# A change to a kernel

A Trainium2 kernel in raw Bass. Each change is traced through the code before it is run; then its result is given, and at the end why.

## The inputs

From the reference program:

~~~python
D_MODEL = 2048
BATCH = 1
SEQ = 256
DEPTH = 1
PLE_DIM = 256
D_FF = 5632
EPS = 1e-6
MLA_HEADS = 8
QK_NOPE = 128
QK_ROPE = 64
QK_HEAD = QK_NOPE + QK_ROPE
V_HEAD = 128
Q_LORA = 512
KV_LORA = 256
ROPE_BASE = 10000.0
Q_BLOCK = 128
MLA_OUT = MLA_HEADS * V_HEAD
MLA_IN = Q_LORA + KV_LORA + QK_ROPE
RWKV_HEAD = 64
RWKV_HEADS = 16
RWKV_DIM = RWKV_HEADS * RWKV_HEAD
DECAY_LORA = 64
AAA_LORA = 64
GATE_LORA = 128
GN_EPS = 64e-5
RWKV_IN = 3 * RWKV_DIM + DECAY_LORA + AAA_LORA + GATE_LORA
D_MIX = MLA_OUT + RWKV_DIM
D_IN = MLA_IN + RWKV_IN
kernel_name = "hymba_mla_rwkv7_macaron_ple"
~~~

The reference program's inputs, by name, type and shape:

~~~text
x: float32 [1, 256, 2048]
p: float32 [1, 1, 256, 256]
norm_ffn1: float32 [1, 2048]
w1_gate: float32 [1, 2048, 5632]
w1_up: float32 [1, 2048, 5632]
w1_down: float32 [1, 5632, 2048]
norm_mix: float32 [1, 2048]
w_in: float32 [1, 2048, 4160]
q_a_norm: float32 [1, 512]
w_q_b: float32 [1, 512, 1536]
kv_a_norm: float32 [1, 256]
w_kv_b: float32 [1, 256, 2048]
q_norm: float32 [1, 192]
k_norm: float32 [1, 192]
mu_shift: float32 [1, 3328]
w0: float32 [1, 1024]
w_w2: float32 [1, 64, 1024]
a0: float32 [1, 1024]
w_a2: float32 [1, 64, 1024]
w_g2: float32 [1, 128, 1024]
k_k: float32 [1, 1024]
k_a: float32 [1, 1024]
r_k: float32 [1, 16, 64]
ln_x_w: float32 [1, 1024]
ln_x_b: float32 [1, 1024]
w_out: float32 [1, 2048, 2048]
norm_ffn2: float32 [1, 2048]
w2_gate: float32 [1, 2048, 5632]
w2_up: float32 [1, 2048, 5632]
w2_down: float32 [1, 5632, 2048]
norm_ple: float32 [1, 2048]
w_ple_gate: float32 [1, 2048, 2048]
w_ple_proj: float32 [1, 256, 2048]
~~~

## The kernel

This version passes the check below. Parts that the changes do not touch are left out, as marked.

~~~python
from contextlib import ExitStack
import numpy as np
import concourse.bass as bass
from concourse import mybir
F32 = mybir.dt.float32
F32R = mybir.dt.float32r
U32 = mybir.dt.uint32
ALU = mybir.AluOpType
ACT = mybir.ActivationFunctionType
X_AXIS = mybir.AxisListType.X
P = 128
SEQ, D, FF, PLE = 256, 2048, 5632, 256
TT = SEQ // P
# ... lines 14 to 19 left out
RH, RN = 16, 64
# ... lines 21 to 25 left out
CHUNK = 64
NCHUNK = SEQ // CHUNK
# ... lines 28 to 53 left out
def constant_table():
    s, t = np.arange(P)[:, None], np.arange(P)[None, :]
    same = (s // CHUNK) == (t // CHUNK)
    cs, ct = s % CHUNK, np.arange(CHUNK)[None, :]
    rate = -np.exp(-0.5)
    parts = {
        "ident": s == t,
        "cum_in": rate * (same & (s <= t)),
        "cum_ex": rate * (same & (s < t)),
        "cum_all": rate * ((s // CHUNK) == np.arange(2)[None, :]),
# ... lines 64 to 70 stand in the diff
    }
    freq = (1.0 / (10000.0 ** (np.arange(0, ROPE, 2, dtype=np.float32) / np.float32(ROPE)))).astype(np.float32)
    ang = np.arange(SEQ, dtype=np.float32)[:, None] * freq[None, :]
    for name, f in (("cos", np.cos), ("sin", np.sin)):
        parts[name] = f(ang).astype(np.float32).reshape(TT, P, HALF).transpose(1, 0, 2).reshape(P, TT * HALF)
    for l in LEVELS:
        odd = np.array([c for c in range(CHUNK) if (c // l) % 2])
        even = np.array([c for c in range(CHUNK) if not (c // l) % 2])
# ... lines 79 to 84 left out
def hybrid_layer(nc, table, w, out):
    where = constant_table()[1]
    ctx = ExitStack()
    with ctx:
# ... lines 89 to 95 left out
        def sb(name, shape, dt=F32, at=None):
            if at is None:
                at = base[0]
                base[0] += -(-size(shape) // 64) * 64
                assert base[0] <= limit, (name, base[0] - limit)
            return nc.alloc_sbuf_tensor_at(name, shape, dt, offset=at)
# ... lines 102 to 119 left out
        def const(name):
            a, n = where[name]
            return con[:, a:a + n]
# ... lines 123 to 168 left out
        B_ = sb("B_", [P, TT, 256])
        Kd = sb("Kd", [P, TT, 256])
        R_ = sb("R_", [P, TT, 256])
        vv = sb("vv", [P, TT, 256])
# ... lines 173 to 175 left out
        ART = sb("ART", [P, 2, TT, 2, P])
        BT = sb("BT", [P, 2, SEQ])
        KT = sb("KT", [P, 2, SEQ])
        X = sb("X", [P, 8, CHUNK], at=HT)
        Q = sb("Q", [P, 8, CHUNK], at=HT + 4096)
# ... lines 181 to 197 stand in the diff
        base[0] = WHI0
        zz = sb("zz", [P, TT, 3, 256])
        pv3 = sb("pv3", [P, TT, 3, 256])
        gc = sb("gc", [P, 6, 256])
# ... lines 202 to 212 left out
        PS = ctx.enter_context(nc.psum_tensor("PS", [P, 8, COLS], F32))
        ident = const("ident")
        def sem(name):
            return ctx.enter_context(nc.semaphore(name))
        gain_loaded, ident_loaded, gains_loaded, con_loaded = map(
            sem, ("gain_loaded", "ident_loaded", "gains_loaded", "con_loaded"))
        x_loaded = [sem(f"x_loaded{q}") for q in range(4)]
        first_hi_ready, first_lo_ready, table_loaded = map(sem, ("first_hi_ready", "first_lo_ready", "table_loaded"))
        raw_loaded = [sem(f"raw_loaded{k}") for k in range(RAW)]
        hi_ready, lo_ready, block_used = map(sem, ("hi_ready", "lo_ready", "block_used"))
        gains_turned, banks_read = sem("gains_turned"), sem("banks_read")
        xT_turned, xT_hi_ready, xT_ready = map(sem, ("xT_turned", "xT_hi_ready", "xT_ready"))
        squares, var_ready, rstd_ready = sem("squares"), sem("var_ready"), sem("rstd_ready")
        qk_var, qk_rstd = sem("qk_var"), sem("qk_rstd")
        silu_ready, h_ready, h_turned, hT_hi_ready, hT_ready = map(
            sem, ("silu_ready", "h_ready", "h_turned", "hT_hi_ready", "hT_ready"))
        vec, pool_chain, zero_row = sem("vec"), sem("pool_chain"), sem("zero_row")
        z_evac, lora_stored, zero_stored = sem("z_evac"), sem("lora_stored"), sem("zero_stored")
        z_stored = [sem(f"z_stored{k}") for k in range(2)]
        lora_loaded, gqk_loaded = sem("lora_loaded"), sem("gqk_loaded")
        lora_mixed, lora_curved, lora_turned, lora_ready = map(sem, ("lora_mixed", "lora_curved", "lora_turned", "lora_ready"))
        lat_squares, lat_turned, lat_hi, lat_ready = map(sem, ("lat_squares", "lat_turned", "lat_hi", "lat_ready"))
        q_evac, kv_evac, q_squares, q_summed, k_squares = map(sem, ("q_evac", "kv_evac", "q_squares", "q_summed", "k_squares"))
        qkn_ready, v4_ready, qk_turned, qT_ready, kT_ready = map(sem, ("qkn_ready", "v4_ready", "qk_turned", "qT_ready", "kT_ready"))
        scored, neg_max, exps, probs_ready, probs_turned, kn_ready = map(
            sem, ("scored", "neg_max", "exps", "probs_ready", "probs_turned", "kn_ready"))
        PT_a, PT_v, attended, head_hi, heads_out = map(sem, ("PT_a", "PT_v", "attended", "head_hi", "heads_out"))
        group_loaded, norm_loaded, lora_out, gates_ready, exps_ready = map(
            sem, ("group_loaded", "norm_loaded", "lora_out", "gates_ready", "exps_ready"))
# ... lines 242 to 255 stand in the diff
        block = ctx.enter_context(nc.Block())
        def f32(t):
            return t.bitcast(F32)
        READ_FFN1, READ_OUT, READ_FFN2 = 2, 2 + 4 * NFF, 6 + 4 * NFF
        def load_block(sp, n, src, it=0):
# ... lines 261 to 265 left out
        def split_hi(act, n, it=0):
# ... lines 267 to 272 left out
            nc.scalar.activation(whi[:, n % WHI, 0:wd], raw[:, n % RAW, 0:wd], ACT.Copy).then_inc(hi_ready, 1)
        def split_lo(dve, n, it=0):
# ... lines 275 to 280 left out
            nc.vector.tensor_tensor(wlo[:, n % WLO, 0:wd], raw[:, n % RAW, 0:wd], f32(whi[:, n % WHI, 0:wd]),
                                    ALU.subtract).then_inc(lo_ready, 1)
# ... lines 283 to 311 left out
        def xT_parts_hi(act, k, units):
            for u in units:
                act.wait_ge(xT_turned, 8 * k + u + 1)
                for j in range(2):
                    kt = 2 * u + j
                    ins = nc.scalar.activation(xT_hi[:, kt, :], PS[:, turn_bank(k, u), j * SEQ:(j + 1) * SEQ], ACT.Copy,
                                               scale=gains[:, 16 * k + kt:16 * k + kt + 1])
# ... lines 319 to 372 left out
        def pe_ffn(pe, f, B):
# ... lines 374 to 382 left out
            if f == 0:
# ... lines 384 to 386 left out
                nc.tensor.transpose(PS[:, 7, 0:70], gain_rows[:, :], ident[0:70, 0:70]).then_inc(gains_turned, 1)
# ... lines 388 to 398 left out
        def hT_part_hi(act, f, i, it=0, dst=None, b=6):
            act.wait_ge(h_turned, NFF * f + i + 1 + it)
            nc.scalar.activation((dst or hT_hi)[:, :, :].rearrange("p (b j) s -> p b (j s)", b=2), PS[:, b:b + 2, :],
                                 ACT.Copy).then_inc(hT_hi_ready, 1)
        def act_start(act):
            nc.scalar.activation(gate_step[:, 2:3], gains[:, 0:1], ACT.Copy).then_inc(table_loaded, 1)
            xT_parts_hi(act, 0, (0, 1))
            act.wait_ge(raw_loaded[0], 16)
            for c, done in ((slice(0, BLK // 2), first_hi_ready), (slice(BLK // 2, BLK), hi_ready)):
                nc.scalar.activation(whi[:, 0, c], raw[:, 0, c], ACT.Copy).then_inc(done, 1)
# ... lines 409 to 450 left out
        def hT_part_lo(dve, f, i, it=0, dst=None, hi=None, b=6):
            dve.wait_ge(hT_hi_ready, NFF * f + i + 1 + it)
            nc.vector.tensor_tensor((dst or hT_lo)[:, :, :].rearrange("p (b j) s -> p b (j s)", b=2), PS[:, b:b + 2, :],
                                    f32((hi or hT_hi)[:, :, :]).rearrange("p (b j) s -> p b (j s)", b=2),
                                    ALU.subtract).then_inc(hT_ready, 1)
# ... lines 456 to 462 left out
        def dve_start(dve):
            xT_parts_lo(dve, 0, (0, 1))
            for c, begun, done in ((slice(0, BLK // 2), first_hi_ready, first_lo_ready), (slice(BLK // 2, BLK), hi_ready, lo_ready)):
                dve.wait_ge(begun, 1)
                nc.vector.tensor_tensor(wlo[:, 0, c], raw[:, 0, c], f32(whi[:, 0, c]), ALU.subtract).then_inc(done, 1)
# ... lines 468 to 565 left out
        def act_w_in(act):
            xT_parts_hi(act, 1, (4, 5))
            for s in range(4 * NEARLY):
# ... lines 569 to 588 left out
                if s == 25:
                    act.wait_ge(lat_turned, 1)
                    for kt in range(6):
                        dst = hT_hi[:, kt, :] if kt < 4 else kvT_hi[:, kt - 4, :]
                        ins = nc.scalar.activation(dst, PS[:, kt // 2, (kt % 2) * SEQ:(kt % 2 + 1) * SEQ], ACT.Copy,
                                                   scale=gains[:, 64 + kt:65 + kt])
# ... lines 595 to 606 left out
            for half in range(2):
                act.wait_ge(block_used, KVB + half + 1)
                for g in range(2):
                    for t in range(TT):
                        c = (2 * half + g) * COLS
                        ins = nc.scalar.activation(kv[:, t, c:c + COLS], PS[:, 4 * half + 2 * g + t, :], ACT.Copy,
                                                   scale=rstd[:, 10 + t:11 + t])
# ... lines 614 to 662 left out
        def dve_w_in(dve):
            xT_parts_lo(dve, 1, (4, 5))
            for s in range(4 * NEARLY):
# ... lines 666 to 672 left out
                if s == 9:
# ... lines 674 to 677 left out
                    nc.vector.tensor_tensor(zl[:, :, :], zl[:, :, :], pl[:, :, :], ALU.add).then_inc(lora_mixed, 1)
# ... lines 679 to 704 left out
            nc.vector.tensor_scalar(ssq[:, 0, :, :], ssq[:, 0, :, :], 1.0 / QK, EPS, ALU.mult, ALU.add).then_inc(qk_var, 1)
# ... lines 706 to 714 left out
            nc.vector.tensor_scalar(ssq[:, 1, :, :], ssq[:, 1, :, :], 1.0 / QK, EPS, ALU.mult, ALU.add).then_inc(qk_var, 1)
# ... lines 716 to 732 left out
        def pe_mla(pe):
            for it in range(HEADS // 4):
# ... lines 735 to 737 left out
                for side, src in ((0, qn), (1, kn)):
                    pe.wait_ge(qkn_ready, 2 * it + side + 1)
                    if it and side == 0:
                        pe.wait_ge(heads_out, it)
# ... lines 742 to 778 left out
        def act_mla(act):
            for it in range(HEADS // 4):
                if it:
                    act.wait_ge(attended, it)
                nc.scalar.activation(v4[:, :, :, :],
                                     kv[:, :, :].rearrange("p t (h d) -> p t h d", h=HEADS)[:, :, slice(4 * it, 4 * it + 4), NOPE:],
                                     ACT.Copy).then_inc(v4_ready, 1)
                act.wait_ge(qk_turned, 2 * it + 1)
                nc.scalar.activation(qT[:, :, :].rearrange("p (b j) s -> p b (j s)", b=2), PS[:, 0:2, :], ACT.Copy).then_inc(qT_ready, 1)
                nc.scalar.activation(qrT[0:ROPE, :, :].rearrange("p (b j) s -> p b (j s)", b=2), PS[0:ROPE, 2:4, :], ACT.Copy).then_inc(qT_ready, 1)
# ... lines 789 to 794 left out
                for k in (0, 2):
                    act.wait_ge(probs_turned, 3 * it + k + 1)
                    nc.scalar.activation(PT[:, k, :, :], PS[:, 4 + k, :].rearrange("p (h s) -> p h s", h=4), ACT.Copy).then_inc(PT_a, 1)
                act.wait_ge(attended, it + 1)
                nc.scalar.activation(xT_hi[:, slice(4 * it, 4 * it + 4), :], PS[:, 0:2, :].rearrange("p b (j s) -> p (b j) s", j=2),
                                     ACT.Copy).then_inc(head_hi, 1)
        def dve_mla(dve, front):
            for it in range(HEADS // 4):
# ... lines 803 to 825 left out
                nc.vector.tensor_tensor(xT_lo[:, slice(4 * it, 4 * it + 4), :], PS[:, 0:2, :].rearrange("p b (j s) -> p (b j) s", j=2),
                                        hi, ALU.subtract).then_inc(heads_out, 1)
        GROUPS = RH // 4
        def pool_aux(pool):
# ... lines 830 to 842 left out
            pool.dma_start(mul[:, :], w["mu_shift"][3 * RD:].unsqueeze(0).broadcast_to([P, LORA])).then_inc(lora_loaded, 16)
            pool.dma_start(gqk[:, 0, :], w["q_norm"].unsqueeze(0).broadcast_to([P, QK])).then_inc(gqk_loaded, 16)
            pool.dma_start(gqk[:, 1, :], w["k_norm"].unsqueeze(0).broadcast_to([P, QK])).then_inc(gqk_loaded, 16)
# ... lines 846 to 866 left out
        def pool_rwkv(pool):
# ... lines 868 to 873 left out
            def shift(r):
                pool.wait_ge(group_loaded, LOADS * r + LOADS)
                for k in (1, 0, 2):
                    tt(pv3[:, :, k, :], pv3[:, :, k, :], zz[:, :, k, :], ALU.subtract)
                    tt(pv3[:, :, k, :], pv3[:, :, k, :], bc_t(gc[:, k, :]), ALU.mult)
                    g.tensor_tensor(zz[:, :, k, :], zz[:, :, k, :], pv3[:, :, k, :], ALU.add).then_inc(shift_ready, 1)
# ... lines 880 to 890 stand in the diff
                pool.wait_ge(bonus_ready, r + 1)
                pool.wait_ge(norm_loaded, 32 * r + 32)
                tt(b, b, bc_t(lnc[:, 1, :]), ALU.add)
                tt(b, b, k, ALU.mult)
                g.tensor_tensor(k, k, bc_t(lnc[:, 0, :]), ALU.mult).then_inc(norm_used, 1)
            def finish(r):
                pool.wait_ge(out_centred, r + 1)
                pool.wait_ge(norm_used, r + 1)
                if r:
                    pool.wait_ge(heads_out, 2 + r)
                tt(og[:, :, :], oo[:, :, :], gg[:, r % 2, :, :], ALU.mult)
                pool.wait_ge(out_var, r + 1)
                power(hsg[:, 1, :], "minus_half", out_pow)
                if r < GROUPS - 2:
                    key_norm(r + 2)
                pool.wait_ge(out_pow, r + 1)
                tt(by_head(og[:, :, :]), by_head(og[:, :, :]), per_head(hsg[:, 1, :]), ALU.mult)
# ... lines 908 to 920 stand in the diff
                finish(r)
        def rwkv_loads(sp, r):
            cols = bass.ds(256 * r, 256)
            for k in range(3):
# ... lines 925 to 927 left out
                sp.dma_start(gc[:, k, :], w["mu_shift"][c].unsqueeze(0).broadcast_to([P, 256])).then_inc(group_loaded, 16)
            for k, name in enumerate(("k_k", "k_a", "r_k")):
                v = w[name] if name != "r_k" else w[name].rearrange("h n -> (h n)")
                sp.dma_start(gc[:, 3 + k, :], v[cols].unsqueeze(0).broadcast_to([P, 256])).then_inc(group_loaded, 16)
            for k, (m, b) in enumerate((("w_w2", "w0"), ("w_a2", "a0"))):
                sp.dma_start(wl3[0:64, k, :], w[m][:, cols]).then_inc(group_loaded, 16)
                sp.dma_start(wl3[64:65, k, :], w[b][cols].unsqueeze(0)).then_inc(group_loaded, 16)
            sp.dma_start(wl3[:, 2, :], w["w_g2"][:, cols]).then_inc(group_loaded, 16)
        def norm_loads(sp, r):
            for k, name in enumerate(("ln_x_w", "ln_x_b")):
                sp.dma_start(lnc[:, k, :], w[name][bass.ds(256 * r, 256)].unsqueeze(0).broadcast_to([P, 256])).then_inc(norm_loaded, 16)
        def sp_rwkv(sp):
# ... lines 940 to 943 left out
            sp.wait_ge(heads_out, 2)
# ... lines 945 to 948 left out
            for r in range(1, GROUPS):
                sp.wait_ge(norm_used, r)
                norm_loads(sp, r)
                if r < GROUPS - 1:
                    sp.wait_ge(v_handed, r + 1)
                    sp.wait_ge(front_ready, 4 * r + 4)
                    rwkv_loads(sp, r + 1)
        LOADS = 16 * (9 + 3 + 4 + 1)
        INV = LEVELS[1:]
        EARLY, LATER = (0, 1), (2, 3, 4)
        def odd_cols(a, l):
            return a.rearrange("p s (b two l) -> p s b two l", two=2, l=l)[:, :, :, 1, :]
        def even_cols(a, l):
            return a.rearrange("p s (b two l) -> p s b two l", two=2, l=l)[:, :, :, 0, :]
        HALF_BANKS = ((6, 4), (7, 5))
        def pe_gates(pe, r, part):
            if part == 0:
                if r:
                    pe.wait_ge(ak_ready, 2 * r)
                else:
                    pe.wait_ge(heads_out, 2)
# ... lines 970 to 974 left out
            elif part == 1:
                pe.wait_ge(gates_ready, 2 * r + 2)
                for t in range(TT):
                    nc.tensor.matmul(PS[:, 0, t * 256:(t + 1) * 256], lora_t[:, 2, t * P:(t + 1) * P], wl3[:, 2, :],
                                     start=True, stop=True)
                    ins = nc.tensor.matmul(PS[:, 1, t * 256:(t + 1) * 256], const("cum_in"), sigw[:, t, :], start=True, stop=True)
            else:
                pe.wait_ge(exps_ready, 5 * r + 3)
                for t in range(TT):
                    nc.tensor.matmul(PS[:, 0, t * 256:(t + 1) * 256], const("cum_ex"), sigw[:, t, :], start=True, stop=True)
                    for pr in range(2):
                        ins = nc.tensor.matmul(PS[:, 1, pr * 4 + 2 * t:pr * 4 + 2 * t + 2], sigw[:, t, pr * P:(pr + 1) * P],
                                               const("cum_all"), start=True, stop=True)
# ... lines 988 to 998 stand in the diff
            return slice(k * CHUNK, (k + 1) * CHUNK)
        def head(t, pr, par):
            return 4 * t + 2 * pr + par, slice((2 * pr + par) * RN, (2 * pr + par + 1) * RN)
        def score_products(bank, left):
            for t in range(TT):
                for pr in range(2):
                    for c in range(2):
                        for par in range(2):
                            tokens = slice(t * P + c * CHUNK, t * P + (c + 1) * CHUNK)
                            ins = nc.tensor.matmul(PS[half(c), bank + par, (2 * t + pr) * P:(2 * t + pr + 1) * P],
                                                   left[half(par), pr, tokens], ART[half(par), pr, t, :, half(c)],
                                                   start=True, stop=True)
            return ins
# ... lines 1012 to 1019 stand in the diff
        def by_chunks(bank, s, out_col, a, a_cols, b, start=True, stop=True):
            for c in range(2):
                ins = nc.tensor.matmul(PS[half(c), bank, out_col:out_col + CHUNK], a[half(c), s, a_cols], b[half(c)],
# ... lines 1023 to 1041 left out
        def own_tokens(pe, t):
            for pr in range(2):
                for par in range(2):
                    sy, cc = head(t, pr, par)
                    ins = by_chunks(6 + t, sy, cc.start, AB, half(1), U[:, t, cc], start=False, stop=(pr, par) == (1, 1))
            ins.then_inc(ou_done, 1)
        def pe_state(pe, r, nxt):
            pe.wait_ge(ak_ready, 2 * r + 2)
            pe.wait_ge(v_handed, r + 1)
            for s, t, pr, par in systems():
                sy, cc = head(t, pr, par)
# ... lines 1053 to 1055 left out
            for t in range(TT):
                for pr in range(2):
                    for c in range(2):
                        for par in range(2):
                            sy, cc = head(t, pr, par)
                            ins = nc.tensor.matmul(PS[half(par), 4 + c, (2 * pr + t) * CHUNK:(2 * pr + t + 1) * CHUNK],
                                                   alpha[half(c), t, cc], X[half(c), sy, :], start=True, stop=True)
            ins.then_inc(w1_done, 1)
            pe.wait_ge(y_ready, 2 * r + 2)
            for s, t, pr, par in systems():
                sy, cc = head(t, pr, par)
# ... lines 1067 to 1095 stand in the diff
                    for pr in range(2):
                        for par in range(2):
                            sy, cc = head(c, pr, par)
                            by_chunks(6 + c, sy, cc.start, AK, half(1), vv[:, c, cc], start=(pr, par) == (0, 0), stop=False)
                if c == 2:
# ... lines 1101 to 1113 stand in the diff
            for pr in range(2):
                for t in range(TT):
                    ins = nc.tensor.transpose(PS[:, 3, (2 * pr + t) * P:(2 * pr + t + 1) * P], og[:, t, pr * P:(pr + 1) * P], ident)
            ins.then_inc(o_turned, 1)
# ... lines 1118 to 1120 left out
        def pe_rwkv(pe):
            for part in range(3):
                pe_gates(pe, 0, part)
            pe.wait_ge(exps_ready, 5)
# ... lines 1125 to 1128 left out
            for it in range(GROUPS):
                nxt = it + 1 if it < GROUPS - 1 else None
                pe_inverse(pe, it, LATER[:2], nxt)
                if it:
                    pe_out(pe, it - 1)
                pe_inverse(pe, it, LATER[2:], nxt)
                pe_state(pe, it, nxt)
# ... lines 1136 to 1142 stand in the diff
            w_out_block(pe, 2)
        def tiles(a):
            return a.rearrange("p (t c) -> p t c", t=TT)
        def act_gates(act, r, part):
            act.wait_ge(lora_out, 3 * r + part + 1)
# ... lines 1148 to 1150 left out
            elif part == 1:
                if r >= 2:
                    act.wait_ge(o_ready, r - 1)
                nc.scalar.activation(gg[:, r % 2, :, :], tiles(PS[:, 0, :]), ACT.Copy).then_inc(exps_ready, 1)
                nc.scalar.activation(pinv[:, :, :], tiles(PS[:, 1, :]), ACT.Exp, scale=-1.0).then_inc(exps_ready, 1)
# ... lines 1156 to 1162 stand in the diff
        def act_scores(act, r, before):
# ... lines 1164 to 1170 stand in the diff
            nc.scalar.activation(vv[:, :, :], zz[:, :, 2, :], ACT.Copy).then_inc(v_handed, 1)
            nc.scalar.activation(X[:, :, :], const("ident_chunk").unsqueeze(1).broadcast_to([P, 8, CHUNK]), ACT.Copy).then_inc(xinit, 1)
        def act_inverse(act, r, levels, nxt):
            for n in levels:
                l = INV[n]
                for h in range(2):
                    act.wait_ge(inv_q, 10 * r + 2 * n + h + 1)
                    nc.scalar.activation(even_cols(Q[:, 4 * h:4 * h + 4, :], l),
                                         even_cols(PS[:, HALF_BANKS[h][0], 0:256].rearrange("p (s c) -> p s c", s=4), l),
                                         ACT.Copy).then_inc(inv_qs, 1)
                if nxt is not None and n in LATER:
                    act_gates(act, nxt, n - LATER[0])
                if nxt is None and n in LATER[:2]:
                    act.wait_ge(front_ready, 4 * GROUPS)
                    split_hi(act, WOUT + n - LATER[0])
        def act_state(act, r, nxt):
            act.wait_ge(y_done, r + 1)
            for t in range(TT):
# ... lines 1189 to 1199 stand in the diff
            act.wait_ge(o_turned, r + 1)
            nc.scalar.activation(xT_hi[:, bass.ds(2 * r + HEADS, 2), :], PS[:, 3, :].rearrange("p (a s) -> p a s", a=2),
                                 ACT.Copy).then_inc(head_hi, 1)
        def act_rwkv(act):
# ... lines 1204 to 1219 left out
        def dve_rwkv(dve):
# ... lines 1221 to 1225 left out
            def front(r, step):
                r_, k_, v_ = zz[:, :, 0, :], zz[:, :, 1, :], zz[:, :, 2, :]
                if step == 0:
                    dve.wait_ge(shift_ready, 3 * r + 1)
# ... lines 1230 to 1242 left out
                elif step == 4:
                    dve.wait_ge(shift_ready, 3 * r + 2)
                    tt(tmn[:, :, :], r_, k2[:, :, :], ALU.mult)
                    tt(tmn[:, :, :], tmn[:, :, :], bc_t(gc[:, 5, :]), ALU.mult)
                elif step == 5:
                    chain(v.reduce_sum(hsf[:, 1, :], by_head(tmn[:, :, :]), axis=X_AXIS))
                    dve.wait_ge(shift_ready, 3 * r + 3)
                    if r >= 2:
                        dve.wait_ge(o_ready, r - 1)
                    v.tensor_tensor(bonus[:, r % 2, :, :].rearrange("p t (h n) -> p t h n", n=RN), v_.rearrange("p t (h n) -> p t h n", n=RN),
                                    hsf[:, 1, :].rearrange("p (t h) -> p t h", t=TT).unsqueeze(3).broadcast_to([P, TT, 4, RN]),
                                    ALU.mult).then_inc(bonus_ready, 1)
            STEPS = 6
            def with_decay(r, k):
                o, a, b = ((alpha, pex, kk[:, :, :]), (R_, pin, zz[:, :, 0, :]), (B_, pinv, bb[:, :, :]), (Kd, pinv, k2[:, :, :]))[k]
                v.tensor_tensor(o[:, :, :], a[:, :, :], b, ALU.mult).then_inc(front_ready, 1)
            def joins(l, k, n):
                return const(f"join{l}")[:, 32 * k:32 * k + 32].rearrange("p (b l) -> p b l", l=l).unsqueeze(1).broadcast_to(
# ... lines 1261 to 1269 stand in the diff
                        v.tensor_tensor(dst[:, :, :].rearrange("p (x par) c -> p x par c", par=2)[:, :, par, :],
                                        PS[:, b0 + par, :].rearrange("p (x c) -> p x c", x=4),
                                        const(mask).unsqueeze(1).broadcast_to([P, 4, P]), ALU.mult).then_inc(ready, 1)
                masked(AB, "mask_b", ab_done, ab_ready, 4)
# ... lines 1274 to 1276 left out
                v.copy_predicated(odd_cols(X[:, :, :], 1), joins(1, 0, 8), odd_cols(AB[:, :, 0:CHUNK], 1)).then_inc(up_ready, 1)
# ... lines 1278 to 1282 left out
            def inverse(r, levels, nxt, before):
                for n in levels:
                    l, last = INV[n], n == len(INV) - 1
                    for h in range(2):
# ... lines 1287 to 1298 left out
                        elif n in LATER[:2] and h == 1:
                            dve.wait_ge(front_ready, 4 * GROUPS)
                            split_lo(dve, WOUT + n - LATER[0])
                        if before is not None and (n, h) == (0, 1):
                            out_centre(before)
            def state(r, nxt):
                v.memset(S[:, :, :], 0.0).then_inc(s_ready, 1)
                dve.wait_ge(w1_done, r + 1)
                v.tensor_copy(W1T[:, :, :, :].rearrange("p a t (c n) -> p c (a t) n", c=2),
                              PS[:, 4:6, 0:256].rearrange("p c (x n) -> p c x n", x=4)).then_inc(w1_ready, 1)
# ... lines 1309 to 1330 stand in the diff
                ins.then_inc(ou_read, 1)
                dve.wait_ge(ou_read, r + 1)
            def out_centre(r):
                o_ = oo[:, :, :]
                chain(v.reduce_sum(hsg[:, 0, :], by_head(o_), axis=X_AXIS))
                chain(v.tensor_scalar(hsg[:, 0, :], hsg[:, 0, :], 1.0 / RN, None, ALU.mult))
                v.tensor_tensor(by_head(o_), by_head(o_), per_head(hsg[:, 0, :]), ALU.subtract).then_inc(out_centred, 1)
                dve.wait_ge(out_centred, r + 1)
                tt(tmp[:, :, :], o_, o_, ALU.mult)
                chain(v.reduce_sum(hsg[:, 1, :], by_head(tmp[:, :, :]), axis=X_AXIS))
                v.tensor_scalar(hsg[:, 1, :], hsg[:, 1, :], 1.0 / RN, GN_EPS, ALU.mult, ALU.add).then_inc(out_var, 1)
            def out_lo(r):
                dve.wait_ge(head_hi, 3 + r)
                v.tensor_tensor(xT_lo[:, bass.ds(2 * r + HEADS, 2), :], PS[:, 3, :].rearrange("p (a s) -> p a s", a=2),
                                f32(xT_hi[:, bass.ds(2 * r + HEADS, 2), :]), ALU.subtract).then_inc(heads_out, 1)
# ... lines 1346 to 1349 left out
            dve.wait_ge(exps_ready, 5)
# ... lines 1351 to 1383 left out
        def _(sp):
            sp.dma_start(ident, table[:, 0:P]).then_inc(ident_loaded, 16)
# ... lines 1386 to 1439 left out
        def _(pool):
# ... lines 1441 to 1447 left out
            pool.wait_ge(heads_out, 2 + GROUPS)
# ... lines 1449 to 1453 left out
        def _(pe):
            pe.wait_ge(ident_loaded, 16)
            pe.wait_ge(gain_loaded, 16)
            nc.tensor.transpose(PS[:, 7, 0:16], gain_rows[0:16, :], ident[0:16, 0:16]).then_inc(gains_turned, 1)
# ... lines 1458 to 1461 left out
            pe.wait_ge(heads_out, 2 + GROUPS)
# ... lines 1463 to 1495 left out
        def _(act):
# ... lines 1497 to 1501 left out
            for s in range(1, 16):
                split_hi(act, WOUT + s + 2)
                if s == 8:
                    act.wait_ge(p_turned, 1)
                    nc.scalar.activation(hT_hi[:, 0:2, :], PS[:, 0, :].rearrange("p (k s) -> p k s", k=2), ACT.Copy).then_inc(p_hi, 1)
            for half in range(2):
                split_hi(act, PROJ + half + 2)
                act.wait_ge(block_used, PROJ + half + 1)
# ... lines 1510 to 1515 left out
            def gate_out(j):
# ... lines 1517 to 1519 left out
                for t in range(TT):
                    ins = nc.scalar.activation(gate_s[:, j % 2, t, :], PS[:, CHUNK_BANKS[j % 2][t], :], ACT.Sigmoid,
                                               scale=rstd[:, 6 + t:7 + t])
# ... lines 1523 to 1534 left out
            for t, c in LAST_PIECES:
                act.wait_ge((first_tile_done, block_used)[t], (1, GATE + 16)[t])
                nc.scalar.activation(gate_s[:, 1, t, c.start - D + COLS:c.stop - D + COLS],
                                     PS[:, CHUNK_BANKS[1][t], c.start - D + COLS:c.stop - D + COLS],
                                     ACT.Sigmoid, scale=rstd[:, 6 + t:7 + t]).then_inc(gate_ready, 1)
        @block.vector
        def _(dve):
# ... lines 1542 to 1598 left out
~~~

## The check

Each version is built for the chip and then run in the instruction-level simulator with its race detector on. The run must end, and the outputs must be finite and agree with the reference within bounds. A version can fail by a data race, a semaphore race, a deadlock, NaN or inf, wrong values, a read of memory that it has not written, or a refusal by the build. The simulator fills memory that was never written with NaN and refuses most reads of bytes that still belong to an earlier tile.

## Change 1, to the kernel above

~~~diff
--- before.py
+++ after.py
@@ -64,7 +64,6 @@
         "mask_b": np.concatenate([-1.0 * (cs < ct), cs <= ct], 1),
         "mask_k": np.concatenate([cs < ct, cs <= ct], 1),
         "ident_chunk": cs == ct,
-        "two_heads": (s // RN) == (t // RN),
         "half": np.full((P, 1), 0.5),
         "minus_half": np.full((P, 1), -0.5),
         "causal": np.concatenate([np.zeros((P, P)), np.where(t <= s, 0.0, -1e30)], 1),
@@ -181,17 +180,16 @@
         XT = sb("XT", [P, 8, CHUNK])
         AB = sb("AB", [P, 8, 2 * CHUNK])
         AK = sb("AK", [P, 8, 2 * CHUNK])
-        PCM = sb("PCM", [P, NCHUNK, 2, P])
         Y = sb("Y", [P, 8, RN])
-        W2 = sb("W2", [P, TT, 256])
         W1T = sb("W1T", [P, 2, TT, P])
         U = sb("U", [P, TT, 256])
-        S = sb("S", [P, 2, P])
+        S = sb("S", [P, 2, RN])
+        SP = sb("SP", [P, 2, RN])
         oo = sb("oo", [P, TT, 256])
         tmp = sb("tmp", [P, TT, 256])
         og = sb("og", [P, TT, 256])
         hsg = sb("hsg", [P, 2, 8])
-        pc = sb("pc", [P, 2, NCHUNK])
+        pc = sb("pc", [P, 2, 2, NCHUNK])
         base[0] = RAW0 + 4 * BLK * ((WOUT + 2) % RAW)
         wl3 = sb("wl3", [P, 3, 256])
         hsf = sb("hsf", [P, 2, 8])
@@ -242,14 +240,14 @@
         kk_var, kk_pow, out_var, out_pow = map(sem, ("kk_var", "kk_pow", "out_var", "out_pow"))
         norm_used, front_ready, v_handed, turned, AR_a, AR_v = map(
             sem, ("norm_used", "front_ready", "v_handed", "turned", "AR_a", "AR_v"))
-        shift_ready, bonus_ready, PCM_ready, out_centred = map(sem, ("shift_ready", "bonus_ready", "PCM_ready", "out_centred"))
+        shift_ready, bonus_ready, decayed, out_centred = map(sem, ("shift_ready", "bonus_ready", "decayed", "out_centred"))
         ab_done, ak_done, ab_ready, ak_ready = map(sem, ("ab_done", "ak_done", "ab_ready", "ak_ready"))
         xinit, inv_q, inv_qs, inv_x = map(sem, ("xinit", "inv_q", "inv_qs", "inv_x"))
         low_ready, up_ready = sem("low_ready"), sem("up_ready")
         y_done, y_ready, w1_done, w1_ready, w2_done, w2_ready = map(
             sem, ("y_done", "y_ready", "w1_done", "w1_ready", "w2_done", "w2_ready"))
-        ws_done, u_ready, rs_copied, ds_done, s_ready, ou_done, ou_read = map(
-            sem, ("ws_done", "u_ready", "rs_copied", "ds_done", "s_ready", "ou_done", "ou_read"))
+        ws_done, u_ready, rs_done, rs_copied, ds_done, s_ready, ou_done, ou_read = map(
+            sem, ("ws_done", "u_ready", "rs_done", "rs_copied", "ds_done", "s_ready", "ou_done", "ou_read"))
         o_ready, o_turned = sem("o_ready"), sem("o_turned")
         proj_evac, p_loaded, p_turned, p_hi, p_ready, gate_ready, y_added, stored, first_tile_done = map(
             sem, ("proj_evac", "p_loaded", "p_turned", "p_hi", "p_ready", "gate_ready", "y_added", "stored", "first_tile_done"))
@@ -880,11 +878,6 @@
             def key_norm(r):
                 pool.wait_ge(kk_var, r + 1)
                 power(hsf[:, 0, :], "half", kk_pow)
-            def chunk_decay(r):
-                pool.wait_ge(exps_ready, 5 * r + 5)
-                g.tensor_tensor(PCM[:, :, :, :], const("two_heads").unsqueeze(1).unsqueeze(1).broadcast_to([P, NCHUNK, 2, P]),
-                                pc[:, :, :].rearrange("p a c -> p c a").unsqueeze(3).broadcast_to([P, NCHUNK, 2, P]),
-                                ALU.mult).then_inc(PCM_ready, 1)
             def gate_ahead(r):
                 b, k = bonus[:, r % 2, :, :], gg[:, r % 2, :, :]
                 pool.wait_ge(exps_ready, 5 * r + 3)
@@ -908,13 +901,9 @@
                 g.tensor_tensor(og[:, :, :], og[:, :, :], bonus[:, r % 2, :, :], ALU.add).then_inc(o_ready, 1)
             shift(0)
             key_norm(0)
-            chunk_decay(0)
             shift(1)
             key_norm(1)
             for r in range(GROUPS):
-                if r < GROUPS - 1:
-                    pool.wait_ge(s_ready, 4 * r + 4)
-                    chunk_decay(r + 1)
                 gate_ahead(r)
                 if r < GROUPS - 2:
                     shift(r + 2)
@@ -988,11 +977,16 @@
             ins.then_inc(lora_out, 1)
         def systems(lo=0, hi=8):
             return [(s, s // 4, (s // 2) % 2, s % 2) for s in range(lo, hi)]
+        TURN_BANKS, READ_BANKS = (2, 0, 2, 3), (1, 3)
         def turn(pe, r, k):
             pe.wait_ge(front_ready, 4 * r + k + 1)
+            if k == 2:
+                pe.wait_ge(AR_a, 2 * r + 1)
+            if k == 3 and r:
+                pe.wait_ge(rs_copied, 2 * r)
             for pr in range(2):
                 for t in range(TT):
-                    ins = nc.tensor.transpose(PS[:, (k + 2) % 4, (2 * pr + t) * P:(2 * pr + t + 1) * P],
+                    ins = nc.tensor.transpose(PS[:, TURN_BANKS[k], (2 * pr + t) * P:(2 * pr + t + 1) * P],
                                               (alpha, R_, B_, Kd)[k][:, t, pr * P:(pr + 1) * P], ident)
             ins.then_inc(turned, 1)
         def half(k):
@@ -1012,8 +1006,6 @@
         def pe_scores(pe, r):
             pe.wait_ge(AR_a, 2 * r + 2)
             pe.wait_ge(AR_v, 2 * r + 1)
-            if r:
-                pe.wait_ge(rs_copied, 4 * r)
             score_products(4, BT).then_inc(ab_done, 1)
             pe.wait_ge(AR_v, 2 * r + 2)
             score_products(0, KT).then_inc(ak_done, 1)
@@ -1067,29 +1059,36 @@
                 ins = by_chunks(6 + t, sy, cc.start, X, half(0), Y[:, sy, :])
             ins.then_inc(w2_done, 1)
             pe.wait_ge(w1_ready, r + 1)
+            pe.wait_ge(s_ready, 4 * r + 1)
+            if nxt is not None:
+                pe.wait_ge(exps_ready, 5 * nxt + 5)
+            if r:
+                pe.wait_ge(heads_out, 2 + r)
             for c in range(NCHUNK):
-                t, rows = c // 2, slice((c % 2) * CHUNK, (c % 2 + 1) * CHUNK)
-                pe.wait_ge(s_ready, 4 * r + c + 1)
-                for pr in range(2):
-                    ins = nc.tensor.matmul(PS[:, 4, pr * P:(pr + 1) * P], W1T[:, pr, t, :], S[:, pr, :], start=True, stop=True)
-                ins.then_inc(ws_done, 1)
+                t, rows = c // 2, half(c % 2)
+                pairs = [(pr, par, slice(pr * RN, (pr + 1) * RN), head(t, pr, par)[1]) for pr in range(2) for par in range(2)]
                 if c:
-                    pe.wait_ge(rs_copied, 4 * r + c)
-                for pr in range(2):
-                    ins = nc.tensor.matmul(PS[:, 5, pr * P:(pr + 1) * P], ART[:, pr, t, 1, :], S[:, pr, :], start=True, stop=True)
-                ins.then_inc(ws_done, 1)
-                if c == 0 and nxt is not None:
-                    pe.wait_ge(exps_ready, 5 * nxt + 5)
+                    pe.wait_ge(s_ready, 4 * r + c + 1)
+                    for pr, par, out_cols, cc in pairs:
+                        ins = nc.tensor.matmul(PS[rows, 4 + par, out_cols], W1T[half(par), pr, t, rows], S[half(par), pr, :],
+                                               start=True, stop=True)
+                    ins.then_inc(ws_done, 1)
+                if c == 2:
+                    pe.wait_ge(rs_copied, 2 * r + 1)
+                for pr, par, _, cc in pairs:
+                    ins = nc.tensor.matmul(PS[rows, READ_BANKS[par], (2 * t + pr) * RN:(2 * t + pr + 1) * RN],
+                                           ART[half(par), pr, t, 1, rows], S[half(par), pr, :], start=True, stop=True)
+                if c % 2:
+                    ins.then_inc(rs_done, 1)
                 if c < NCHUNK - 1:
-                    for pr in range(2):
-                        nc.tensor.matmul(PS[:, pr, 0:P], ident, S[:, pr, :], start=True, stop=False)
-                    for pr in range(2):
-                        cc = slice(pr * P, (pr + 1) * P)
-                        nc.tensor.matmul(PS[:, pr, 0:P], Kd[rows, t, cc], vv[rows, t, cc], start=False, stop=False)
-                    pe.wait_ge(u_ready, 4 * r + c + 1)
-                    for pr in range(2):
-                        cc = slice(pr * P, (pr + 1) * P)
-                        ins = nc.tensor.matmul(PS[:, pr, 0:P], B_[rows, t, cc], U[rows, t, cc], start=False, stop=True)
+                    for pr, par, out_cols, cc in pairs:
+                        nc.tensor.matmul(PS[half(par), 0, out_cols], Kd[rows, t, cc], vv[rows, t, cc], start=pr == 0, stop=False)
+                    if c:
+                        pe.wait_ge(u_ready, 3 * r + c)
+                    else:
+                        pe.wait_ge(w2_ready, 2 * r + 1)
+                    for pr, par, out_cols, cc in pairs:
+                        ins = nc.tensor.matmul(PS[half(par), 0, out_cols], B_[rows, t, cc], U[rows, t, cc], start=False, stop=pr == 1)
                     ins.then_inc(ds_done, 1)
                 if c < 2:
                     pe.wait_ge(w2_ready, 2 * r + c + 1)
@@ -1101,13 +1100,10 @@
                     own_tokens(pe, 0)
                 if nxt is not None and c == 1:
                     turn(pe, nxt, 0)
-                if nxt is not None and c == 2:
-                    pe.wait_ge(heads_out, 2 + r)
-                    turn(pe, nxt, 1)
             if nxt is not None:
-                turn(pe, nxt, 2)
-                turn(pe, nxt, 3)
-            pe.wait_ge(u_ready, 4 * r + 4)
+                for k in range(1, 4):
+                    turn(pe, nxt, k)
+            pe.wait_ge(u_ready, 3 * r + 3)
             own_tokens(pe, 1)
         def pe_out(pe, r):
             pe.wait_ge(o_ready, r + 1)
@@ -1136,7 +1132,6 @@
                 if nxt is not None:
                     pe_scores(pe, nxt)
                     pe_inverse(pe, nxt, EARLY, None)
-            pe.wait_ge(rs_copied, 4 * GROUPS)
             w_out_block(pe, 0)
             w_out_block(pe, 1)
             pe_out(pe, GROUPS - 1)
@@ -1156,7 +1151,7 @@
                 nc.scalar.activation(pin[:, :, :], tiles(PS[:, 1, :]), ACT.Exp).then_inc(exps_ready, 1)
             else:
                 nc.scalar.activation(pex[:, :, :], tiles(PS[:, 0, :]), ACT.Exp).then_inc(exps_ready, 1)
-                nc.scalar.activation(pc[:, :, :], PS[:, 1, 0:8].rearrange("p (a c) -> p a c", a=2), ACT.Exp).then_inc(exps_ready, 1)
+                nc.scalar.activation(pc[:, r % 2, :, :], PS[:, 1, 0:8].rearrange("p (a c) -> p a c", a=2), ACT.Exp).then_inc(exps_ready, 1)
         def act_alpha(act, r):
             act.wait_ge(turned, 4 * r + 1)
             nc.scalar.activation(ART[:, :, :, 0, :], PS[:, 2, :].rearrange("p (a t c) -> p a t c", a=2, t=TT), ACT.Copy).then_inc(AR_a, 1)
@@ -1164,7 +1159,7 @@
             if before is None:
                 act_alpha(act, r)
             act.wait_ge(turned, 4 * r + 3)
-            nc.scalar.activation(BT[:, :, :], PS[:, 0, :].rearrange("p (a c) -> p a c", a=2), ACT.Copy).then_inc(AR_a, 1)
+            nc.scalar.activation(BT[:, :, :], PS[:, 2, :].rearrange("p (a c) -> p a c", a=2), ACT.Copy).then_inc(AR_a, 1)
             if before is not None:
                 act.wait_ge(ou_done, 2 * before + 2)
             act.wait_ge(bonus_ready, r + 1)
@@ -1189,11 +1184,18 @@
                 nc.scalar.activation(Y[:, 4 * t:4 * t + 4, :].rearrange("p s c -> p (s c)"), PS[:, 6 + t, 0:256], ACT.Copy).then_inc(y_ready, 1)
             act.wait_ge(w2_done, r + 1)
             for t in range(TT):
-                nc.scalar.activation(W2[:, t, :], PS[:, 6 + t, 0:256], ACT.Copy).then_inc(w2_ready, 1)
-            for c in range(NCHUNK):
-                rows = slice((c % 2) * CHUNK, (c % 2 + 1) * CHUNK)
-                act.wait_ge(ws_done, 8 * r + 2 * c + 2)
-                nc.scalar.activation(oo[rows, c // 2, :], PS[rows, 5, 0:256], ACT.Copy).then_inc(rs_copied, 1)
+                nc.scalar.activation(U[:, t, :], PS[:, 6 + t, 0:256], ACT.Copy, scale=-1.0).then_inc(w2_ready, 1)
+            for c in range(1, NCHUNK):
+                if c < NCHUNK - 1:
+                    act.wait_ge(s_ready, 4 * r + c + 1)
+                    for pr in range(2):
+                        ins = nc.scalar.activation(SP[:, pr, :], S[:, pr, :], ACT.Copy, scale=pc[:, r % 2, pr, c:c + 1])
+                    ins.then_inc(decayed, 1)
+                if c % 2:
+                    act.wait_ge(rs_done, 2 * r + c // 2 + 1)
+                    nc.scalar.activation(oo[:, c // 2, :].rearrange("p (pr par n) -> p par pr n", pr=2, par=2),
+                                         PS[:, 0:4, :].rearrange("p (x y) (t pr n) -> p x y t pr n", y=2, t=4, pr=2)[:, :, 1, c // 2, :, :],
+                                         ACT.Copy).then_inc(rs_copied, 1)
                 if nxt is not None and c == 1:
                     act_alpha(act, nxt)
         def act_out(act, r):
@@ -1261,9 +1263,9 @@
                     [P, n, 32 // l, l]).bitcast(U32)
             def scores(r):
                 dve.wait_ge(turned, 4 * r + 2)
-                v.tensor_copy(ART[:, :, :, 1, :], PS[:, 3, :].rearrange("p (a t c) -> p a t c", a=2, t=TT)).then_inc(AR_v, 1)
+                v.tensor_copy(ART[:, :, :, 1, :], PS[:, 0, :].rearrange("p (a t c) -> p a t c", a=2, t=TT)).then_inc(AR_v, 1)
                 dve.wait_ge(turned, 4 * r + 4)
-                v.tensor_copy(KT[:, :, :], PS[:, 1, :].rearrange("p (a c) -> p a c", a=2)).then_inc(AR_v, 1)
+                v.tensor_copy(KT[:, :, :], PS[:, 3, :].rearrange("p (a c) -> p a c", a=2)).then_inc(AR_v, 1)
                 def masked(dst, mask, done, ready, b0):
                     dve.wait_ge(done, r + 1)
                     for par in range(2):
@@ -1309,22 +1311,29 @@
                 dve.wait_ge(w2_ready, 2 * r + 2)
                 for c in range(NCHUNK):
                     rows = slice((c % 2) * CHUNK, (c % 2 + 1) * CHUNK)
-                    dve.wait_ge(ws_done, 8 * r + 2 * c + 1)
-                    v.scalar_tensor_tensor(U[rows, c // 2, :], PS[rows, 4, 0:256], -1.0, W2[rows, c // 2, :],
-                                           ALU.mult, ALU.subtract).then_inc(u_ready, 1)
+                    if c:
+                        u = U[rows, c // 2, :].rearrange("p (pr par n) -> p par pr n", pr=2, par=2)
+                        dve.wait_ge(ws_done, 3 * r + c)
+                        v.tensor_tensor(u, u, PS[rows, 4:6, 0:P].rearrange("p b (pr n) -> p b pr n", pr=2),
+                                        ALU.subtract).then_inc(u_ready, 1)
                     if c < NCHUNK - 1:
+                        dve.wait_ge(ds_done, 3 * r + c + 1)
                         if c == 0:
-                            dve.wait_ge(PCM_ready, r + 1)
-                        dve.wait_ge(ds_done, 3 * r + c + 1)
-                        v.tensor_tensor(S[:, :, :], PS[:, 0:2, 0:P], PCM[:, c, :, :],
-                                        ALU.mult).then_inc(s_ready, 1)
+                            v.tensor_tensor(S[:, :, :], PS[:, 0, 0:P].rearrange("p (pr n) -> p pr n", pr=2),
+                                            pc[:, r % 2, :, 0:1].broadcast_to([P, 2, RN]), ALU.mult).then_inc(s_ready, 1)
+                        else:
+                            dve.wait_ge(decayed, 2 * r + c)
+                            for pr in range(2):
+                                ins = v.scalar_tensor_tensor(S[:, pr, :], PS[:, 0, pr * RN:(pr + 1) * RN], pc[:, r % 2, pr, c:c + 1],
+                                                             SP[:, pr, :], ALU.mult, ALU.add)
+                            ins.then_inc(s_ready, 1)
                     if nxt is not None:
                         if c == 0:
                             dve.wait_ge(exps_ready, 5 * nxt + 5)
                         for k in ((0,), (1,), (2, 3), ())[c]:
                             with_decay(nxt, k)
             def add_inner(r):
-                dve.wait_ge(rs_copied, 4 * r + 4)
+                dve.wait_ge(rs_copied, 2 * r + 2)
                 for t in range(TT):
                     dve.wait_ge(ou_done, 2 * r + t + 1)
                     ins = v.tensor_tensor(oo[:, t, :], oo[:, t, :], PS[:, 6 + t, 0:256], ALU.add)
~~~

### Trace

1. Hunks in order.
- `two_heads` leaves the table.
- `PCM` and `W2` go. `S` becomes [P,2,64], `SP` is new, and `pc` gains a parity dimension.
- Semaphores: `PCM_ready` goes; `decayed` and `rs_done` are added.
- Pool: `chunk_decay` and its waits on `s_ready` and `exps_ready` go.
- `turn` uses banks 2,0,2,3, with waits on `AR_a` and `rs_copied`; reads use banks 1 and 3.
- `pe_scores` loses its `rs_copied` wait.
- `pe_state`: per-head 64-wide matmuls, ws in banks 4/5, reads in 1/3, update in 0. The `heads_out` wait moves to the front.
- `pe_rwkv` loses the final `rs_copied` wait.
- ACT: `pc[:, r % 2]`, BT from bank 2, `U = -W2`, `SP`, and two wide `oo` copies.
- DVE: ART from bank 0, KT from bank 3, in-place `U`, new `S` update, `rs_copied, 2 * r + 2`.

2. Space. `PCM` frees 4·2·128·4 = 4096 bytes and `W2` 2048. `S` and `SP` together take 1024, as the old `S` did. `pc` rises from 32 to 64 bytes, still one 64-byte slot. The region shrinks. `two_heads` has no printed reader left, and `const` looks names up by offset.

3. Layout of the state. `Kd[rows, t, cc]` is [64 tokens, 64 key channels], so the output lands on `half(par)` with columns `pr*64`. That gives S[key, value] with key channels on partitions. `pc` holds channels on partitions, with index (pr, chunk) from `pr * 4 + 2 * t`. The decay scalar `pc[:, r % 2, pr, c:c + 1]` therefore matches. The old update was (S + KᵀV + BᵀU)·pc; the new one is PS·pc + S·pc. At c=0 S is zero, so PS·pc suffices. The algebra agrees.

4. Does `start=pr==0` spoil a partial sum in bank 0? Order is (0,0),(0,1),(1,0),(1,1). The first clears the bits on partitions 0-63, the second on 64-127. The Trainium skill's PSUM page has `first_mm` clear the whole bank, but only on the written quadrants. (1,0) and (1,1) meet clear bits in columns 64-127 and overwrite. All four B matmuls then add. No start falls between a write and its add on the same partitions.

5. Row tiles in one bank. ws and reads contract over `half(par)`, and the bank is chosen by par (4/5 and 1/3), so different row tiles use different banks. The update contracts over `rows`: row tile 0 at c=0, 1 at c=1. Between them PE waits `s_ready, 4r+2`, set after DVE reads bank 0. Turn 1 into bank 0 follows the wait `s_ready, 4r+4` at c=3. Closed.

6. Counts, r=0. `s_ready`: memset 1, then c=0,1,2 give 2,3,4; PE waits 1,2,3,4. `ws_done` at c=1,2,3 gives 1,2,3; DVE waits `3 * r + c`. `u_ready` gives 1,2,3; PE waits 1 and 2, then 3 before `own_tokens(pe, 1)`. `ds_done` gives 1,2,3. `decayed` gives 1,2, matched by `2 * r + c`. `rs_done` gives 1,2, and `rs_copied` gives 1,2. For r=3 the bases are 12, 9, 6; the same steps end at 16, 12, 12, 12, 8, 8, 8.

7. Can the loop lock? At c=1 ACT issues SP before waiting for `rs_done`, so DVE gets `decayed`. PE c=1 needs `u_ready` 1, whose DVE op needs only ws. Then `turn(nxt,0)` needs `front_ready, 4*nxt+1`, issued by DVE at c=0. ACT's alpha copy follows that turn, and its c=2 SP needs `s_ready` 3, already coming from DVE c=1. PE c=2 needs `rs_copied` 1, issued before the alpha copy. No cycle. Turn 2 needs `AR_a, 2*nxt+1`, that same alpha copy; turn 3 needs `rs_copied, 2r+2`, which ACT gives from `rs_done` alone.

8. Is the earlier `heads_out, 2 + r` wait satisfiable? It needs `out_lo(r-1)`. The old code waited for the same value inside c=2, before the ws that DVE's c=3 needed, and `state` contains no `out_lo`. So for r=1,2 `out_lo(r-1)` already stood before `state(r)`. For r=3 the deciding DVE order is left out; `pe_out(pe, it - 1)` is uniform on PE. No printed line opposes it. The wait covers bank 3 against the readers of the previous output transpose.

9. U. ACT writes -W2 for both t; PE c=0 waits `w2_ready, 2r+1` and reads rows 0-63 of t=0. DVE waits `w2_ready, 2r+2`, then subtracts at c=1,2,3. Result -W2-W1S, as before. The view `p par pr n` pairs bank 4+par, column pr·64 with U column (2pr+par)·64. `own_tokens(0)` comes at c=2, after `u_ready` 3r+1. The previous group's PE reads of U precede `w2_done`. One PSUM input and one SBUF input: legal.

10. S and SP hazards. DVE overwrites S at c=1 only after `ds_done` 3r+2 (PE's S reads precede it, and matmuls complete in program order) and `decayed` (ACT has read S). ACT rewrites SP at c=2 after `s_ready` 4r+3, which follows DVE's SP read. ACT reading its own `pc` is ordered through DVE: `exps_ready` then `s_ready`. ScalarE and VectorE queues are strict FIFO, and DVE's same-engine values pass through these semaphores. `pc[r%2]` is rewritten for r+2 after `state(r)` ends; the parity buffer lets the next group's values arrive early. The r=0 read follows `dve.wait_ge(exps_ready, 5)`.

11. The wide copy. 512 columns split as (t=4, pr=2, n=64), so `[:, :, 1, c // 2, :, :]` picks banks 1 and 3, column t·128+pr·64, equal to `(2 * t + pr) * RN`. All 128 rows were written by chunks 2t and 2t+1 before `rs_done`. PE writes these banks for t=1 only after `rs_copied` 2r+1. Meanwhile PE uses 0, 2, 4, 5, 6: bank 2, inside the stride, is not touched by the copy.

12. Turn banks. Bank 2 holds alpha, then B after `AR_a`. Bank 0 holds R, copied before KT scores by `AR_v, 2r+2`. Bank 3 holds K, likewise. KT scores into bank 1 follow turn 3's `rs_copied`. AB scores into banks 4/5 follow `u_ready, 3r+3`, so the dropped wait in `pe_scores` is not needed. For r=0 bank 0 is free by `exps_ready, 5`. At c=0 banks 0/1 are free by `exps_ready, 5*nxt+5`, or for the last group by `ak_ready`.

13. Pool. Was `s_ready, 4r+4` ordering anything else? `gate_ahead` waits `exps_ready`, `bonus_ready`, `norm_loaded`; `shift(r+2)` waits `group_loaded`, whose loads SP holds until `front_ready` and `v_handed`; `finish` waits `out_centred` and `heads_out`. Each has its own guard.

14. The last removed wait, before `w_out_block(pe, 0)`. Its banks are left out. Old reads used bank 5; new ones use 1 and 3. Bank 3 in `pe_out` is guarded by `o_ready`, reached through `add_inner`'s `rs_copied, 2 * r + 2`. If the first output blocks wrote bank 1, ACT's c=3 copy could collide. The p transpose read from bank 0 during those blocks, and bank 3 for `pe_out`, hint at banks 4-7, but nothing printed settles it.

15. Weighing. Counts, layouts, bank clearing and buffer reuse all close. The riskiest new access is ACT's read of banks 1 and 3, closed within the loop by `pe.wait_ge(rs_copied, 2 * r + 1)` and in the turn by `rs_copied, 2 * r`. The remainder is the unseen bank choice of the output blocks, which would be a data race. The forecast is a pass.

Verdict before the run: it passes the check (chance of passing: 82 in 100).

### Result

The version failed with a data race.

~~~text
RaceCondition: Single-core race (core 0)
WRITE(raw_49) without proper synchronization with prior op READ(wl3_126) which is PE instruction #5361, but this WRITE is only synchronized with PE instructions through #5334. The current op is SDMA packets on HWDGE queue of SP (qSPDynamicHW) engines 0,1,2,3,4,5,6,7,8,9,10,11,12,13,14,15 (#257 on engine 0).
Prior Instruction I-4195 :  PE Matmult out=[dt.float32@PS_set+256:[[4096, 128], [1, 256]]] in=[dt.float32@wl3_126_set+512:[[768, 128], [1, 256]], dt.float32@lora_t_72_set+640:[[768, 128], [1, 128]]] start_tensor_calc=True stop_tensor_calc=True tile_size=(128, 128) tile_position=(0, 0) 
Current Instruction I-439 :  SP DMACopy wait:S[lo_ready]>=173 out=[dt.float32@raw_49_set+2048:[[6144, 128], [512, 4], [1, 512]]] in=[dt.float32@in_w_out_set+2097152:[[2048, 128], [262144, 4], [1, 512]]] queue=qSPDynamicHW mode=Copy oob_is_err=True cce_op=AluOpType.bypass single_packet=False ant_dge_precooked=True  update:S[raw_loaded1]+=16
~~~

## Trying a fix

The DMA writes slot 1 of `raw` (`raw_loaded1`); the earlier PE read is `wl3[:, 2, :]` in `pe_gates` part 1, t=1. `wl3` shares slot `(WOUT + 2) % RAW`, so the load is likely block WOUT+2, issued after `sp_rwkv`. Its `lo_ready` wait concerns `raw`, not `wl3`. SP's last wait in `sp_rwkv` is `norm_used` 3, from `gate_ahead(2)`. Before the change Pool had waited there for `s_ready` 12 and, in `chunk_decay(3)`, `exps_ready` 20, so SP inherited group 3's gate reads. Removing them leaves `exps_ready` 13; step 13 checked Pool's operands, not SP. `hsf`, in the same slot, loses its DVE ordering too. SP needs `front_ready` 16, which follows both; waiting on SP avoids delaying Pool artificially.

~~~diff
--- before.py
+++ after.py
@@ -943,4 +943,5 @@
                     sp.wait_ge(front_ready, 4 * r + 4)
                     rwkv_loads(sp, r + 1)
+            sp.wait_ge(front_ready, 4 * GROUPS)
         LOADS = 16 * (9 + 3 + 4 + 1)
         INV = LEVELS[1:]
~~~

`front_ready` 16 comes from `with_decay(3, 3)` in `state(2)`, after `exps_ready` 20, `s_ready` 12 and group 3's `front` steps. It therefore covers the last uses of `wl3` and `hsf`. SP has already issued group 3's loads and `norm_loads(sp, 3)`, so no cycle appears. The remaining risk is a later fault the first one hid, chiefly the unprinted banks of `w_out_block` after the dropped `rs_copied` wait. A pass is expected. Chance of passing: 87 in 100.

The patched version passed the check.

The run confirms that the added wait removes the reported race and that no hidden fault followed; the patched version was not run on a chip. It cures the fault, and gives up starting that load before DVE's `with_decay(3, 3)`. Covering `hsf` assumes left-out calls of `front`. That the load is issued after `sp_rwkv` also rests on left-out lines; that a wait at the end of `sp_rwkv` removed the race bears it out. "not SP" is too strong: step 13 says "loads SP holds until `front_ready` and `v_handed`". Restoring Pool's two waits before `gate_ahead` would give SP the order that it had before; that version was not run.

## Why change 1 failed

The rule is that a DMA may write over memory that a compute engine has used only after a wait or an explicit drain on the issuing queue that follows, directly or through other queues, each of that engine's accesses. The DMA page of the Trainium skill has any semaphore wait done by the issuing sequencer before it dispatches the DMA, so nothing holds the write back later. Before the change, two waits on Pool gave SP that order at second hand, through an increment made after them. A chip could be harmed: a DMA could overwrite gate weights before PE reads them.

The trace in hindsight. Step 13 went wrong. It asked the right question about `s_ready, 4r+4`, then closed with "Each has its own guard" without asking who waits on the increments that Pool makes afterwards. It credited `v_handed` and `front_ready` to the loads of a next group, but `if r < GROUPS - 1` skips both at r=3, and it did not follow SP beyond them. Step 2's sums hold; what step 13 needed is that `wl3` and `hsf` lie in the weight ring, which no step notes.

Step 15 repeats the fault of step 13 when it says that "buffer reuse" closes and that only the bank choice of the output blocks remains. Step 14's worry over `w_out_block` is not what the message reports, and the patched version passed without the removed wait. Its remark that the printed transposes "hint at banks 4-7" rested on the uses of banks 0 and 3 alone, which say nothing of banks 1 and 2. Step 11's list of the banks that PE uses leaves out bank 7, which `by_chunks(6 + c, ...)` writes at c=1; the copy does not read that bank, so its conclusion stands.

To carry over. When a block with waits is removed from a queue, follow each semaphore that the queue raises afterwards to its waiters, and check whether they relied on the removed waits before reading or reusing memory, above all memory laid over a load ring.
